# A change to a kernel

A Trainium2 kernel in raw Bass. Each change is traced through the code before it is run; then its result is given, and at the end why.

## The inputs

From the reference program:

~~~python
D_MODEL = 1024
BATCH = 1
SEQ = 512
DEPTH = 2
RW_HEADS = 8
RW_HEAD_DIM = 64
RW_WIDTH = RW_HEADS * RW_HEAD_DIM
RW_DECAY_RANK = 64
RW_ICLR_RANK = 64
RW_GATE_RANK = 128
RW_COLS = 3 * RW_WIDTH + RW_DECAY_RANK + RW_ICLR_RANK + RW_GATE_RANK
RW_GN_EPS = 64e-5
RET_HEADS = 4
RET_QK_DIM = 64
RET_V_DIM = 128
RET_QK_WIDTH = RET_HEADS * RET_QK_DIM
RET_V_WIDTH = RET_HEADS * RET_V_DIM
RET_COLS = 2 * RET_QK_WIDTH + 2 * RET_V_WIDTH
RET_CHUNK = 128
ROPE_BASE = 10000.0
SG_GROUPS = 4
SG_CHUNK = 128
SG_WIDTH = 512
SG_GROUP_DIM = SG_WIDTH // SG_GROUPS
SG_COLS = 2 * SG_WIDTH
N_BRANCH = 3
BRANCH_WIDTH = 512
GATE_COLS = N_BRANCH * D_MODEL
IN_COLS = RW_COLS + RET_COLS + SG_COLS + GATE_COLS
D_FF = 2816
CONV_WIDTH = 3
EPS = 1e-6
DEPTH_2 = 1
MEM_LEN = 256
HEAD_DIM = 64
CONV_CH = D_MODEL // 4
ATTN_HEADS = (3 * D_MODEL // 4) // HEAD_DIM
ATTN_WIDTH = ATTN_HEADS * HEAD_DIM
MIX_WIDTH = CONV_CH + ATTN_WIDTH
IN_WIDTH = 2 * CONV_CH + 3 * ATTN_WIDTH
MEM_HEADS = 4
def setup_inputs(seed=0):
    out = dict(first_inputs(seed))
    for name, value in second_inputs(seed + 1).items():
        if name != "x":
            out[name + "_2"] = value
    return out
def setup_inputs(seed=0):
    import zlib
    import numpy as np
    out = dict(_drawn_inputs(seed))
    spreads = {}
    factors = {'rw_w_up': 8.0,
     'rw_a0': 2.961,
     'rw_k_k': 3.79,
     'rw_k_a': 2.928,
     'rw_lnx_g': 2.936,
     'sg_ln_g': 3.261,
     'sg_ln_b': 5.347,
     'conv_ln_g_2': 3.464,
     'conv_ln_b_2': 4.935,
     'conv_out_g_2': 4.209,
     'xattn_norm_g_2': 8.0,
     'mem_norm_g_2': 8.0,
     'b_group_2': 26.408,
     'b_router_2': 58.08,
     'final_norm_g_2': 7.918,
     'moe_norm_g_2': 8.0}
    for name, (base, spread) in spreads.items():
        noise = np.random.default_rng([zlib.crc32(name.encode()), seed]).standard_normal(out[name].shape)
        drawn = base * np.exp(spread * noise) if base else spread * noise
        out[name] = __import__('jax').numpy.asarray(drawn.astype(out[name].dtype))
    for name, factor in factors.items():
        out[name] = (out[name] * factor).astype(out[name].dtype)
    return out
~~~

## The kernel

This version passes the check below. Parts that the changes do not touch are left out, as marked.

~~~python
from contextlib import ExitStack
import numpy as np
import concourse.bass as bass
from concourse import mybir
F32 = mybir.dt.float32
F32R = mybir.dt.float32r
ALU = mybir.AluOpType
ACT = mybir.ActivationFunctionType
AX = mybir.AxisListType
P = 128
D = 1024
S = 512
KD = D // P
DEPTH = 2
RW_W = 512
RW_T = 14
# ... lines 17 to 65 left out
    return ap.rearrange("p a b -> p (a b)")
class Named:
# ... lines 68 to 73 stand in the diff
    for s in sems["all"]:
        sync.sem_clear(s)
def sem_set(nc, ctx, prefix, names):
    named, every = {}, []
    for n in names.split():
        n, _, k = n.partition("*")
        made = [ctx.enter_context(nc.semaphore(f"{prefix}_{n}{i if k else ''}")) for i in range(int(k or 1))]
        named[n] = made if k else made[0]
        every += made
# ... lines 83 to 95 left out
class FrontWork:
    def __init__(self, nc, T, homes):
        def at(home, skip, name, *shape, dt=F32):
            return over(nc, home + skip * 1024, "front_" + name, *shape, dt=dt)
# ... lines 100 to 102 left out
        scaled = at(runs, 0, "scaled_a", 4, S), at(beta, 0, "scaled_b", 4, S)
        self.early_lo = lambda k: early_lo[k // 4][:, k % 4, :]
        self.scaled = lambda k: scaled[k // 4][:, k % 4, :]
# ... lines 106 to 125 left out
def front_phase(nc, T, f, stale, weights, layer, R, homes, y_ret, y_sg):
    p, nxt = R.p, T.sems["next"]
    jobs, half = 2 * FRONT_CHUNKS, KD // 2
    col = lambda name, j: T.lc[:, LCOLS[name][0] + j:LCOLS[name][0] + j + 1]
    B = FrontWork(nc, T, homes)
    qk, vt, g, u, v = B.qk, B.vt, B.g, y_sg, B.v
    def h_parts(n):
        if Z_JOBS <= n < EARLY_JOBS:
            return (lambda k: B.early_hi[:, k, :]), B.early_lo
        return (lambda k: T.h_hi[:, k, :]), (lambda k: T.h_lo[:, k, :])
# ... lines 136 to 142 stand in the diff
        def raw(c, t):
            s = c % 2
# ... lines 145 to 147 left out
        def split(w, c, t):
            if token_chunk(c):
                return w[:, t, :, :].rearrange("p k c -> p (k c)").rearrange("p (k c) -> p k c", k=half)
            return w[:, t, :, :]
# ... lines 152 to 154 left out
        def _(sync):
# ... lines 156 to 165 left out
            for c in range(2, FRONT_CHUNKS):
                sync.wait_ge(f["w_lo"], 2 * (c - 2) + 2)
                sync.dma_start(T.w[:, c % 2, 0:KD * 256], weights(FRONT_ORDER[c])).then_inc(f["w_full"][c % 2], 16)
# ... lines 169 to 179 left out
            sync.wait_ge(f["masks_loaded"], 16)
        @block.gpsimd
# ... lines 182 to 188 stand in the diff
                pool.wait_ge(f["centred"], m + 1)
                nc.gpsimd.tensor_tensor(v[:, m, :], v[:, m, :], B.rows[:, 0, :], ALU.mult).then_inc(f["scaled"], 1)
                pool.wait_ge(f["scaled"], m + 1)
# ... lines 192 to 204 left out
                    grow((n - 26) // 2)
        @block.tensor
# ... lines 207 to 213 stand in the diff
                    pe.wait_ge(f["early_hi"], KD)
                    pe.wait_ge(f["early_lo"], KD)
                for m in range(4):
# ... lines 217 to 219 left out
                    for lhs, w in ((h_hi, hi), (h_lo, hi), (h_hi, lo)):
                        if w is lo and m == 0:
                            pe.wait_ge(f["w_lo"], n + 1)
                        for k in range(half):
                            mm = nc.tensor.matmul(bank, lhs(half * t + k)[:, m * P:m * P + P], w[:, k, :],
                                                  start=t == 0 and m % 2 == 0 and k == 0 and lhs is h_hi and w is hi,
                                                  stop=t == 1 and m % 2 == 1 and k == half - 1 and w is lo)
                    if t == 1 and m == 1:
                        mm.then_inc(f["half"], 1)
                mm.then_inc(f["done"], 1)
# ... lines 230 to 247 stand in the diff
                pe.wait_ge(f["rotated"], 4)
                for jc in range(4):
# ... lines 250 to 253 left out
            def values(h):
# ... lines 255 to 259 left out
                for jc in range(4):
                    pe.wait_ge(f["decayed"], 4 * h + jc + 1)
                    mm = nc.tensor.matmul(T.ps[6][:, jc * P:S], vt[:, jc, h * P:h * P + P],
                                          B.sc[:, jc, 0:S - jc * P], start=(jc == 0), stop=(jc == 3),
                                          skip_group_check=True)
# ... lines 265 to 327 left out
        def _(act):
            def high(n):
                c, t = n // 2, n % 2
                if c < 2:
                    act.wait_ge(nxt["w_full"][c], 16)
                else:
                    act.wait_ge(f["w_full"][c % 2], 16 * (c // 2))
                nc.scalar.copy(split(w_hi, c, t), raw(c, t)).then_inc(f["w_hi"], 1)
# ... lines 336 to 363 left out
            def square(h):
                act.wait_ge(f["summed"], h + 1)
                nc.scalar.activation(B.ret_tmp[:, 1, :], T.ps[6][:, :], ACT.Square).then_inc(f["squared"], 1)
# ... lines 367 to 371 left out
            def low_rank():
                act.wait_ge(f["shifted"], 2)
                act.wait_ge(nxt["cols"], 16)
# ... lines 375 to 399 left out
            def take_rk(j):
                if j == 0:
# ... lines 402 to 409 stand in the diff
                if n == 8:
                    act.wait_ge(f["early_lo"], KD)
# ... lines 412 to 415 left out
                if n + 2 < jobs:
                    high(n + 2)
# ... lines 418 to 603 left out
def rwkv_chunk_phases(nc, T, pre, rec, R, home, fetch_first):
# ... lines 605 to 629 left out
    for c in range(NCH // 4):
# ... lines 631 to 743 left out
        with nc.Block() as block:
# ... lines 745 to 777 left out
            def _(act):
                for n, B, first, bank in steps:
                    right, u, change, y = T.ps[bank:bank + 4]
                    act.wait_ge(rec["right_done"], n + 1)
                    nc.scalar.copy(flat(Rs[:, :, :]), right[:, 0:PAIRS * C]).then_inc(rec["right_taken"], 1)
# ... lines 783 to 785 left out
                    nc.scalar.copy(R.y[:, :, chunk_tokens(4 * c + n)], y[:, 0:PAIRS * C].rearrange(
                        "p (j t) -> p j t", j=PAIRS)).then_inc(rec["y_taken"], 1)
            @block.vector
            def _(dve):
                for n, B, first, bank in steps:
# ... lines 791 to 798 left out
                                            ALU.mult).then_inc(rec["state_ready"], 1)
RWKV_PRE_SEMS = "turned turned_taken t1_done t1_taken lt_ready bt_ready dve products masked x_ready xt_ready step_done"
# ... lines 801 to 807 stand in the diff
def back_chunk(n):
    if n < OUTS:
# ... lines 810 to 817 left out
def back_fetch(T, sems, layer):
    def fetch(sync, c):
        s, full = c % 2, sems["w_full"][c % 2]
        if c < 12:
            part = pick(T.dram["w_merge"], layer, 4 * BACK_ORDER[c // 4] + c % 4)
            sync.dma_start(T.merge_first[:, :] if c == 0 else T.w[:, s, 0:12 * 256], part).then_inc(full, 16)
# ... lines 824 to 834 left out
class BackWork:
    def __init__(self, nc, home):
        def at(skip, name, *shape, dt=F32):
            return over(nc, home + int(skip * 1024), "back_" + name, *shape, dt=dt)
        self.y_hi, self.y_lo = at(24, "y_hi", 12, S, dt=F32R), at(0, "y_lo", 12, S, dt=F32R)
        self.merged, self.m_lo = at(52, "merged", KD, S), at(52, "m_lo", KD, S, dt=F32R)
        self.sq, self.up, self.rstd = at(70, "sq", PAIRS, S), at(86, "up", RW_W), at(124, "rstd", PAIRS, S)
        self.w_hi, self.w_lo = at(88, "w_hi", 2, KD, P, dt=F32R), at(96, "w_lo", 2, KD, P, dt=F32R)
        self.m_hi, self.sig = at(104, "m_hi", KD, S, dt=F32R), at(120, "sig", 2, S)
        self.made_hi, self.made_lo = at(0, "made_hi", FT, S, dt=F32R), at(44, "made_lo", FT, S, dt=F32R)
# ... lines 845 to 850 stand in the diff
    y_tiles = {0: slice(8, 12), 1: slice(0, 4), 2: slice(4, 8)}
    halves = (slice(0, S // 2), slice(S // 2, S))
    col = lambda name, j: T.lc[:, LCOLS[name][0] + j:LCOLS[name][0] + j + 1]
    fetch = back_fetch(T, f, layer)
    nxt = T.sems["next"]
    y_rw = R.y
    y = [part[:, k, :] for part in (y_ret, y_sg, y_rw) for k in range(4)]
    def raw(n):
        c = back_chunk(n)
        s = c % 2
        if n < OUTS:
            tile, branch = n // 2, n % 2
            k, cols = slice(KD, 12) if branch else slice(0, KD), slice((tile % 2) * P, (tile % 2) * P + P)
            w = T.w[:, s, 0:12 * 256] if c else T.merge_first
            return w.rearrange("p (k c) -> p k c", k=12)[:, k, cols]
# ... lines 866 to 877 left out
    def split(w, n):
        return w[:, n % 2, 0:depth(n), :]
    with nc.Block() as block:
        @block.sync
        def _(sync):
            clear(sync, stale)
            clear(sync, nxt)
            sync.dma_start(B.up[:, :], R.up()[:, 1, :]).then_inc(f["loaded"], 16)
            fetch(sync, 1)
            sync.wait_ge(f["w_full"][0], 16)
            fetch(sync, 2)
            for c in range(3, BACK_CHUNKS):
                sync.wait_ge(f["w_lo"], BACK_LAST[c - 2] + 1)
                fetch(sync, c)
                if c == 13:
                    sync.wait_ge(f["out_done"], PAIRS)
                    sync.dma_start(B.taps[:, :, :], T.dram["ffn_conv"][ds(layer, 1)].rearrange(
                        "l p j c -> p (l j) c")).then_inc(f["taps_loaded"], 16)
                    sync.dma_start(T.ng2[:, :], pick(T.dram["next_gains"], layer + 1)).then_inc(nxt["gains"], 16)
# ... lines 897 to 912 left out
        def _(pe):
# ... lines 914 to 931 left out
                passes(2 * i, T.ps[bank][:, :], *h_tiles, every, True, True).then_inc(f["done"], 1)
# ... lines 933 to 935 left out
                passes(2 * i + 1, T.ps[bank + 1][:, :], *tiles, every, True, True).then_inc(f["done"], 1)
# ... lines 937 to 953 left out
            def out_tile(m):
# ... lines 955 to 961 left out
                if m == 0:
# ... lines 963 to 966 left out
                    pe.wait_ge(f["w_lo"], n + 1)
# ... lines 968 to 975 left out
                    passes(n, T.ps[4 + m % 2][:, :], *m_tiles, every, True, True).then_inc(f["done"], 1)
            def up_first():
                pe.wait_ge(f["w_hi"], UPS + 1)
                for k in range(KD):
                    pe.wait_ge(f["u_hi"], k + 1)
                    nc.tensor.matmul(T.ps[0][:, :], B.w_hi[:, 0, k, :], h_hi[:, k, :], start=(k == 0), stop=False)
                pe.wait_ge(f["w_lo"], UPS + 1)
                for k in range(KD):
                    nc.tensor.matmul(T.ps[0][:, :], B.w_lo[:, 0, k, :], h_hi[:, k, :], start=False, stop=False)
                for k in range(KD):
                    pe.wait_ge(f["u_lo"], k + 1)
# ... lines 987 to 989 left out
            def up_tile(j, t):
                n = UPS + 2 * j + t
                if t == 0 and j >= 2:
                    pe.wait_ge(f["made"], j - 1)
                pe.wait_ge(f["w_hi"], n + 1)
                passes(n, T.ps[2 * (j % 2) + t][:, :], *h_tiles, every, True, True).then_inc(f["done"], 1)
            def down_part(m, q):
# ... lines 997 to 1000 left out
                if m == 0:
                    pe.wait_ge(f["made"], first_k + nk)
# ... lines 1003 to 1005 left out
            def sum_next(m):
                if m == KD - 2:
                    pe.wait_ge(f["sq_added"], KD - 2 + m)
# ... lines 1009 to 1015 stand in the diff
            for i in range(24):
# ... lines 1017 to 1023 left out
            pe.wait_ge(f["sq_added"], KD - 2)
            sum_squares(B.sq_sum, True)
            up_first()
            pe.wait_ge(f["x_squared"], KD)
            sum_squares(B.x_sq[:, 1, :], False)
# ... lines 1029 to 1032 left out
            for m in range(KD):
                for q in range(3):
# ... lines 1035 to 1040 stand in the diff
            def high(n):
                if n < BACK_JOBS:
                    c = back_chunk(n)
                    act.wait_ge(f["w_full"][c % 2], back_loaded(c))
                    nc.scalar.copy(split(B.w_hi, n), raw(n)).then_inc(f["w_hi"], 1)
            def high_y(tiles):
                for k in range(tiles.start, tiles.stop):
                    nc.scalar.copy(B.y_hi[:, k, :], y[k]).then_inc(f["y_hi"], 1)
            def squares():
                for j in range(PAIRS):
                    act.wait_ge(f["centred"], j + 1)
                    nc.scalar.activation(B.sq[:, j, :], y_rw[:, j, :], ACT.Square).then_inc(f["squared"], 1)
# ... lines 1053 to 1060 left out
            def high_m(m):
                act.wait_ge(f["added"], 16 + m + 1)
                nc.scalar.copy(B.m_hi[:, m, :], B.merged[:, m, :]).then_inc(f["m_hi"], 1)
            def square_x(m, n):
                act.wait_ge(f["x_added"], n + 1)
                if m >= 2:
# ... lines 1067 to 1073 stand in the diff
                    f["u_hi"], 1)
            high(0)
            high(1)
            high_y(y_tiles[1])
            for i in range(24):
                act.wait_ge(f["done"], 2 * i + 1)
                high(2 * i + 2)
# ... lines 1081 to 1086 left out
                high(2 * i + 3)
# ... lines 1088 to 1104 left out
            act.wait_ge(f["taps_loaded"], 16)
            for j in range(FT):
                s = j % 2
                for t in range(2):
                    act.wait_ge(f["done"], UPS + 2 * j + t + 1)
                    high(UPS + 2 * j + t + 2)
                    if t == 0 and j >= 2:
                        act.wait_ge(f["made"], j - 1)
                    act.wait_ge(f["scaled"], 2 * j + t + 1)
                    nc.scalar.activation(B.conv[:, 2 * s + t, :], B.un[:, 2 * s + t, :], ACT.Identity,
                                         bias=B.taps[:, j, 4 * t + 3:4 * t + 4],
                                         scale=B.taps[:, j, 4 * t + 2:4 * t + 3]).then_inc(
                                             (f["gate_taken"], f["val_taken"])[t], 1)
                act.wait_ge(f["conv_done"], j + 1)
                nc.scalar.activation(B.conv[:, 2 * s, :], B.conv[:, 2 * s, :], ACT.Silu).then_inc(f["silu_done"], 1)
            for m in range(KD):
# ... lines 1121 to 1126 stand in the diff
                nc.scalar.activation(h_hi[:, m, :], xT[:, m, :], ACT.Identity, scale=T.ng[:, m:m + 1]).then_inc(
                    f["z_hi"], 1)
                square_x(m, KD + m)
        @block.vector
        def _(dve):
            link = Chain(dve, f["clock"])
            def low_y(tiles, before):
                for n, k in enumerate(range(tiles.start, tiles.stop)):
                    dve.wait_ge(f["y_hi"], before + n + 1)
                    nc.vector.tensor_tensor(B.y_lo[:, k, :], y[k], B.y_hi[:, k, :].bitcast(F32),
                                            ALU.subtract).then_inc(f["y_lo"], 1)
# ... lines 1138 to 1165 left out
            def low_m(m):
                dve.wait_ge(f["m_hi"], m + 1)
                nc.vector.tensor_tensor(B.m_lo[:, m, :], B.merged[:, m, :], B.m_hi[:, m, :].bitcast(F32),
                                        ALU.subtract).then_inc(f["m_lo"], 1)
            def add_x(m, cols):
                nc.vector.tensor_tensor(xT[:, m, cols], xT[:, m, cols], T.ps[4 + m % 2][:, cols], ALU.add).then_inc(
# ... lines 1172 to 1181 stand in the diff
                    c, u = B.conv[:, 2 * s + t, :], B.un[:, 2 * s + t, :]
                    dve.wait_ge(f["done"], UPS + 2 * j + t + 1)
                    nc.vector.tensor_tensor(u, T.ps[2 * s + t][:, :], B.x_rstd[:, :], ALU.mult).then_inc(f["scaled"], 1)
                    tap = lambda q: B.taps[:, j, 4 * t + q:4 * t + q + 1]
                    dve.wait_ge(f["scaled"], 2 * j + t + 1)
                    dve.wait_ge((f["gate_taken"], f["val_taken"])[t], j + 1)
# ... lines 1188 to 1191 left out
                    if t == 0:
                        st.then_inc(f["conv_done"], 1)
                    else:
                        link(st)
                dve.wait_ge(f["silu_done"], j + 1)
                product, hi, lo = B.conv[:, 2 * s, :], B.made_hi[:, j, :], B.made_lo[:, j, :]
                link(nc.vector.tensor_tensor(product, product, B.conv[:, 2 * s + 1, :], ALU.mult))
                link(nc.vector.tensor_copy(hi, product))
                nc.vector.tensor_tensor(lo, product, hi.bitcast(F32), ALU.subtract).then_inc(f["made"], 1)
# ... lines 1201 to 1215 left out
            for m in range(KD):
                dve.wait_ge(f["done"], OUTS + m + 1)
                add_x(m, every)
                dve.wait_ge(f["u_hi"], m + 1)
                nc.vector.scalar_tensor_tensor(out=h_lo[:, m, :], in0=xT[:, m, :], scalar=gain[:, m:m + 1],
                                               in1=h_hi[:, m, :].bitcast(F32), op0=ALU.mult,
                                               op1=ALU.subtract).then_inc(f["u_lo"], 1)
# ... lines 1223 to 1225 left out
            dve.wait_ge(f["taps_loaded"], 16)
            for j in range(FT):
                convolve(j)
            dve.wait_ge(nxt["gains"], 16)
            nc.vector.tensor_tensor(T.ng[:, :], T.ng2[:, 0:KD], T.ng2[:, KD:2 * KD], ALU.mult).then_inc(
                f["gains_made"], 1)
            dve.wait_ge(f["gains_made"], 1)
            for m in range(KD):
                dve.wait_ge(f["done"], DOWNS + 3 * m + 3)
# ... lines 1235 to 1241 stand in the diff
    for first in range(0, P, 32):
        other = first ^ 32
        sync.dma_start(out[first:first + 32], x[other:other + 32]).then_inc(sem, 16)
# ... lines 1245 to 1249 left out
def next_home(nc):
    return -(-nc.sbuf_base // 32) * 32
def over(nc, home, name, *shape, dt=F32):
    return nc.alloc_sbuf_tensor_at(f"{name}_{nc.next_id()}", [P, *shape], dt, offset=home).ap()
def shared(nc, ctx, dram):
    def sb(name, *shape):
        return ctx.enter_context(nc.sbuf_tensor(name, [P, *shape], F32))
    T = Named()
    T.dram = dram
    T.xT = sb("xT", KD, S)
    T.hT_home = next_home(nc)
    T.hT = sb("hT", KD, S)
    T.w_home = next_home(nc)
    T.w = sb("w", 2, 12 * 256)
    T.ident, T.head_ones, T.ones = sb("ident", P), sb("head_ones", P), sb("ones", P)
    T.lc, T.scalars, T.g2 = sb("layer_cols", NLCOL), sb("scalars", 4), sb("gains2", NGCOL)
    T.ng = sb("next_gain", KD)
    T.eps = lambda e: T.scalars[:, (EPS, GN_EPS, LN_EPS).index(e):][:, 0:1]
    T.half_17ln2 = T.scalars[:, 3:4]
    T.ps = [ctx.enter_context(nc.psum_tensor(f"bank{i}", [P, 512], F32)) for i in range(8)]
    return T
def pick4(dram, i):
    return dram[ds(i, 1)].rearrange("l p a c -> p (l a) c")
def resident_parts(nc, ctx, T):
# ... lines 1274 to 1283 stand in the diff
        def _(sync):
            sync.dma_start(T.ng2[:, :], pick(T.dram["next_gains"], 0)).then_inc(T.sems["next"]["gains"], 16)
            for k in range(KD):
                sync.dma_start(T.xT[:, k, :], T.dram["xT"][:, k, :]).then_inc(sems["x_full"][k], 16)
# ... lines 1288 to 1290 left out
            for dst, src in loads:
                sync.dma_start(dst, src).then_inc(sems["loaded"], 16)
            for s in range(2):
                next_fetch(T, sync, 0, s)
            sync.wait_ge(sems["loaded"], 16 * len(loads))
        @block.gpsimd
        def _(pool):
            nc.gpsimd.memset(T.ones[:, :], 1.0).then_inc(sems["ones_ready"], 1)
            for k in range(1, KD, 2):
                pool.wait_ge(sems["x_full"][k], 16)
                nc.gpsimd.tensor_tensor(sq[:, k, :], T.xT[:, k, :], T.xT[:, k, :], ALU.mult).then_inc(
                    sems["squared_pool"], 1)
        @block.scalar
        def _(act):
            act.wait_ge(sems["gains_made"], 1)
            for k in range(KD):
                act.wait_ge(sems["x_full"][k], 16)
                nc.scalar.activation(T.h_hi[:, k, :], T.xT[:, k, :], ACT.Identity, scale=T.ng[:, k:k + 1]).then_inc(
# ... lines 1309 to 1320 stand in the diff
            nc.vector.tensor_tensor(T.ng[:, :], T.ng2[:, 0:KD], T.ng2[:, KD:2 * KD], ALU.mult).then_inc(
                sems["gains_made"], 1)
            dve.wait_ge(sems["gains_made"], 1)
# ... lines 1324 to 1330 stand in the diff
def layers(nc, ctx, T):
    ss = lambda prefix, names: sem_set(nc, ctx, prefix, names)
    back, start = ss("back", BACK_SEMS), ss("start", START_SEMS)
# ... lines 1334 to 1339 left out
    with nc.Fori(0, DEPTH) as layer:
        gain = lambda name: T.lc[:, LCOLS[name][0]:LCOLS[name][1]]
        w_in = lambda c: pick(d["w_in"], layer, c)
        with ExitStack() as rw:
            homes = []
            def keep(name, *shape):
                homes.append(next_home(nc))
                return rw.enter_context(nc.sbuf_tensor(name, [P, *shape], F32))
# ... lines 1348 to 1352 left out
            rw.enter_context(nc.sbuf_tensor("rw_gap", [P, S - PAIRS * NCH], F32))
# ... lines 1354 to 1364 left out
    T.after_layers = back
# ... lines 1366 to 1389 left out
        def at(skip, name, *shape, dt=F32):
            return over(nc, home + int(skip * 1024), "mid_" + name, *shape, dt=dt)
        self.w_hi, self.w_lo = at(0, "w_hi", 2, KD, P, dt=F32R), at(8, "w_lo", 2, KD, P, dt=F32R)
# ... lines 1393 to 1406 left out
        self.turns, self.x_sq, self.inv = at(44, "turns", S), at(46, "x_sq", 4, S), at(54, "inv", 2)
# ... lines 1408 to 1412 left out
class Routing:
    def __init__(self, nc, T, home):
        E, G = N_EXPERTS, N_GROUPS
        top = [home]
        def at(skip, name, *shape, dt=F32):
            return over(nc, home + int(skip * 1024), "moe_" + name, *shape, dt=dt)
        def then(name, *shape, dt=F32):
            made = over(nc, top[0], "moe_" + name, *shape, dt=dt)
# ... lines 1421 to 1423 left out
        self.h_hi, self.h_lo = at(80, "h_hi", 4, D, dt=F32R), at(96, "h_lo", 4, D, dt=F32R)
        self.xg, self.sq, self.sq_sum = at(112, "xg", 2, S), at(116, "sq", 2, S), at(120, "sq_sum", S)
# ... lines 1426 to 1429 left out
        self.before, self.slots = then("before", P), then("slots", SLOTS)
# ... lines 1431 to 1453 left out
def mid_phase(nc, T, f, stale, home, M, moe):
    B = MidWork(nc, T, home)
# ... lines 1456 to 1458 left out
    xT, half = T.xT, KD // 2
    z_hi, z_lo = T.h_hi, T.h_lo
# ... lines 1461 to 1465 left out
    def raw(n):
        c, t = n // 2, n % 2
        if c in MID_TOKENS:
# ... lines 1469 to 1474 stand in the diff
    def mem_lo(k):
        return B.mem_lo[k // 4][:, k % 4, :]
# ... lines 1477 to 1487 left out
    with nc.Block() as block:
        @block.sync
        def _(sync):
            clear(sync, stale)
            def fetch(c):
                sync.dma_start(T.w[:, c % 2, 0:KD * 256], pick(T.dram["w_mid"], c)).then_inc(f["w_full"][c % 2], 16)
# ... lines 1494 to 1498 left out
            for c in range(2, MID_CHUNKS):
                sync.wait_ge(f["w_lo"], 2 * (c - 2) + 2)
# ... lines 1501 to 1519 left out
            fetch_down(sync, T, moe, M, 0)
# ... lines 1521 to 1527 stand in the diff
                pool.wait_ge(f["sq_ready"], k + 1)
                if k == 0:
                    nc.gpsimd.tensor_copy(M.sq_sum[:, :], M.sq[:, 0, :]).then_inc(f["sq_added"], 1)
                else:
                    pool.wait_ge(f["sq_added"], k)
                    nc.gpsimd.tensor_tensor(M.sq_sum[:, :], M.sq_sum[:, :], M.sq[:, k % 2, :], ALU.add).then_inc(
                        f["sq_added"], 1)
# ... lines 1535 to 1554 left out
        def _(pe):
            def columns(n, bank, hi, lo, ks, start, stop):
                first, last = ks[0], ks[-1]
                for k in ks:
                    nc.tensor.matmul(bank, B.w_hi[:, n % 2, k, :], hi(k), start=start and k == first, stop=False)
                for k in ks:
                    nc.tensor.matmul(bank, B.w_hi[:, n % 2, k, :], lo(k), start=False, stop=False)
                pe.wait_ge(f["w_lo"], n + 1)
                for k in ks:
                    mm = nc.tensor.matmul(bank, B.w_lo[:, n % 2, k, :], hi(k), start=False, stop=stop and k == last)
                return mm
            def feature_job(n, hi, lo, width=S, hook=None, late_hook=None):
# ... lines 1567 to 1597 stand in the diff
                    if t == 0 and o == 0:
                        pe.wait_ge(f["took"][b], c)
                    for lhs, w in ((hi_of, hi), (lo_of, hi), (hi_of, lo)):
                        if w is lo and m == 0:
                            pe.wait_ge(f["w_lo"], n + 1)
                        for k in range(half):
                            mm = nc.tensor.matmul(bank, lhs(half * t + k)[:, m * P:m * P + P], w[:, k, :],
                                                  start=t == 0 and o == 0 and k == 0 and lhs is hi_of and w is hi,
                                                  stop=t == 1 and k == half - 1 and w is lo
                                                  and (o == 1 or tiles == 2))
                mm.then_inc(f["done"], 1)
            def out_job(n):
# ... lines 1610 to 1616 stand in the diff
                    pe.wait_ge(f["conv_hi"], 2)
                    pe.wait_ge(f["conv_lo"], 2)
                    pe.wait_ge(f["swung_act"], 4 * ATT_PAIRS)
                    pe.wait_ge(f["swung_dve"], 4 * ATT_PAIRS)
                columns(n, T.ps[t][:, :], hi, lo, range(2, KD), True, True)
                columns(n, T.ps[2 + t][:, :], hi, lo, range(2), True, True).then_inc(f["done"], 1)
            def sum_x(k):
                pe.wait_ge(f["x_squared"], k + 1)
                nc.tensor.matmul(T.ps[3][:, :], T.ones[:, :], B.x_sq[:, k % 4, :], start=(k == 0),
# ... lines 1626 to 1717 left out
            def cross_scores(h):
                first = 2 + 2 * (h % 2)
# ... lines 1720 to 1724 left out
                for m in range(4):
                    for e in range(2):
                        mm = nc.tensor.matmul(T.ps[first + m // 2][:, (m % 2) * MEM_LEN:(m % 2 + 1) * MEM_LEN],
                                              B.q[:, 2 * h + e, m * P:m * P + P], B.mem_k[:, 2 * h + e, :],
                                              start=(e == 0 and m % 2 == 0), stop=(e == 1 and m % 2 == 1),
                                              skip_group_check=True)
# ... lines 1731 to 1810 left out
                between(n)
            def out_part(n, ks):
# ... lines 1813 to 1819 stand in the diff
            out_part(CROSS_OUT, range(4))
            cross_scores(3)
# ... lines 1822 to 1845 left out
            def turn_logits():
# ... lines 1847 to 1850 left out
                pe.wait_ge(f["sq_added"], last)
# ... lines 1852 to 1868 left out
            def rank():
                pe.wait_ge(f["chosen_ready"], 1)
                pe.wait_ge(f["took"][1], MID_CHUNKS)
                nc.tensor.matmul(T.ps[1][:, 0:4 * E], M.before[:, :], flat(M.chosen[:, :, :]), start=True, stop=False,
                                 skip_group_check=True)
# ... lines 1874 to 1897 left out
        def _(act):
            def high(n):
                if n < MID_JOBS:
                    c = n // 2
                    if c < 2:
                        act.wait_ge(T.sems["next"]["w_full"][c], 16)
                    else:
                        act.wait_ge(f["w_full"][c % 2], 16 * (c // 2))
                    nc.scalar.copy(split(B.w_hi, n), raw(n)).then_inc(f["w_hi"], 1)
# ... lines 1907 to 1951 left out
            def take_swung(g, u):
                for j in (0, 2):
                    act.wait_ge(f["swung"], 8 * g + 4 * u + j + 1)
                    nc.scalar.copy(B.pT[:, u, j, :], T.ps[2 + j][:, :]).then_inc(f["swung_act"], 1)
            def put(g):
                act.wait_ge(f["summed"], g + 1)
                if g < 3:
                    nc.scalar.copy(B.a[:, g, :], T.ps[6][:, :]).then_inc(f["a_kept"], 1)
# ... lines 1960 to 1964 left out
                square = B.sq if g else B.a_sum
                nc.scalar.activation(square[:, :], T.ps[6][:, :], ACT.Square).then_inc(f["a_squared"], 1)
# ... lines 1967 to 1977 left out
            def cross_take(h):
                act.wait_ge(f["x_swung"], 2 * h + 1)
                nc.scalar.copy(B.x_pT[:, h % 2, 0, :], T.ps[6][:, :]).then_inc(f["x_swung_act"], 1)
            def cross_high(h):
                for e in range(2):
                    act.wait_ge(f["x_out"], 2 * h + e + 1)
                    nc.scalar.copy(T.h_hi[:, 2 * h + e, :], T.ps[2 + 2 * (h % 2) + e][:, :]).then_inc(f["o_hi"], 1)
            def weigh_tile(k):
                act.wait_ge(f["took"][k % 2], (CROSS_OUT + k) // 2 + 1)
                if k < last:
# ... lines 1988 to 1990 left out
                    nc.scalar.activation(M.xg[:, k % 2, :], xT[:, k, :], ACT.Identity,
                                         scale=gain("moe_norm_g_2", k)).then_inc(f["xg_ready"], 1)
                if k >= 2:
                    act.wait_ge(f["sq_added"], k - 1)
                nc.scalar.activation(M.sq[:, k % 2, :], xT[:, k, :], ACT.Square).then_inc(f["sq_ready"], 1)
            def high_tile(k):
# ... lines 1997 to 2004 stand in the diff
                act.wait_ge(f["done"], n + 1)
                high(n + 2)
# ... lines 2007 to 2024 left out
                if n == 5:
                    act.wait_ge(f["r_turned"], 1)
                    nc.scalar.copy(B.r_col[:, :], T.ps[5][:, 0:4]).then_inc(f["r_taken"], 1)
# ... lines 2028 to 2031 left out
                if n == 7:
                    act.wait_ge(f["mem_turned"], 1)
                    nc.scalar.copy(B.rm_col[:, :], T.ps[5][:, 0:2]).then_inc(f["mem_taken"], 1)
# ... lines 2035 to 2387 left out
                    dve.sem_inc(f["conv_done"], 1)
# ... lines 2389 to 2425 left out
def experts_phase(nc, T, sems, stale, M, quads, first_quad, first=False):
# ... lines 2427 to 2438 left out
        def in_loop(eng, n, first=0):
# ... lines 2440 to 2541 left out
                pe.wait_ge(sems["x_squared"], k + 1)
# ... lines 2543 to 2557 left out
                pe.wait_ge(sems["made"], g + 1)
# ... lines 2559 to 2620 left out
                                     scale=slot_gate[:, s, 2 * b + 1:2 * b + 2]).then_inc(sems["silu_done"], 1)
# ... lines 2622 to 2659 left out
                                sems["x_squared"], 1)
# ... lines 2661 to 2668 left out
                dve.wait_ge(sems["silu_done"], g + 1)
                nc.vector.scalar_tensor_tensor(out=mid[:, :], in0=up_banks[1][:, :],
                                               scalar=slot_gate[:, s, 2 * b + 1:2 * b + 2], in1=sil[:, :],
                                               op0=ALU.mult, op1=ALU.mult).then_inc(sems["made"], 1)
# ... lines 2673 to 2753 left out
                                               in1=root[:, :], op0=ALU.mult, op1=ALU.mult).then_inc(sems["scaled"], 1)
# ... lines 2755 to 2757 left out
                sync.wait_ge(sems["scaled"], k + 1)
                sync.dma_start(out[:, k, :], T.hT[:, k, :]).then_inc(sems["done"], 16)
            clear(sync, stale)
            sync.wait_ge(sems["done"], 16 * KD)
            clear(sync, sems)
def block_two(nc, T, out):
    stored = T.sems["stored"]
    gain = lambda name: T.g2[:, GCOLS[name][0]:GCOLS[name][1]]
    with ExitStack() as ctx:
        mid, moe = sem_set(nc, ctx, "mid", MID_SEMS), sem_set(nc, ctx, "moe", MOE_SEMS)
        home = next_home(nc)
        ctx.enter_context(nc.sbuf_tensor("mid_rest", [P, 134 * 256 - 64], F32))
# ... lines 2770 to 2788 left out
        T = shared(nc, ctx, dram)
        T.sems = shared_sems(nc, ctx)
# ... lines 2791 to 2833 left out
def layout(a):
# ... lines 2835 to 2849 left out
    first = np.arange(RW_T, RW_T + 20)
    order = np.concatenate([first[:12], [12, 13], first[12:], [4, 0, 5, 1, 6, 2, 7, 3, 8, 9, 10, 11]])
    cols = (order[:, None] * P + np.arange(P)[None, :]).reshape(-1)
# ... lines 2853 to 2895 left out
def kernel(**inputs):
# ... lines 2897 to 2900 left out
    dram = {name[3:]: nc.dram_tensor(name, a.shape, mybir.dt.from_np(a.dtype), kind="ExternalInput").ap()
# ... lines 2902 to 2906 left out
~~~

## The check

Each version is built for the chip and then run in the instruction-level simulator with its race detector on. The run must end, and the outputs must be finite and agree with the reference within bounds. A version can fail by a data race, a semaphore race, a deadlock, NaN or inf, wrong values, a read of memory that it has not written, or a refusal by the build. The simulator fills memory that was never written with NaN and refuses most reads of bytes that still belong to an earlier tile.

## Change 1, to the kernel above

~~~diff
--- before.py
+++ after.py
@@ -68,6 +68,18 @@
     pass
 def next_fetch(T, sync, which, s):
     sync.dma_start(T.w[:, s, 0:KD * 256], pick(T.dram["next_w"], which, s)).then_inc(T.sems["next"]["w_full"][s], 16)
+def next_high(nc, T, act, t):
+    act.wait_ge(T.sems["next"]["w_full"][0], 16)
+    raw = T.w[:, 0, 0:KD * 256].rearrange("p (k c) -> p k c", k=KD)[:, :, t * P:t * P + P]
+    nc.scalar.copy(T.next_hi[:, t, :, :], raw).then_inc(T.sems["next"]["w_hi"], 1)
+NEXT_READY = 7
+def next_products(nc, T, pe, z_hi, z_lo):
+    pe.wait_ge(T.sems["next"]["w_hi"], 1)
+    for parts, ready in ((T.h_hi, z_hi), (T.h_lo, z_lo)):
+        for k in range(NEXT_READY):
+            pe.wait_ge(ready, k + 1)
+            nc.tensor.matmul(T.ps[0][:, :], T.next_hi[:, 0, k, :], parts[:, k, :], start=k == 0 and parts is T.h_hi,
+                             stop=False, skip_group_check=True)
 def next_cols(T, sync, which):
     sync.dma_start(T.lc[:, :], pick(T.dram["layer_cols"], which)).then_inc(T.sems["next"]["cols"], 16)
 def clear(sync, sems):
@@ -136,7 +148,9 @@
     with ExitStack() as ctx:
         def part(name, *shape, dt=F32):
             return ctx.enter_context(nc.sbuf_tensor(f"front_{name}", [P, *shape], dt))
-        w_hi, w_lo = part("w_hi", 2, KD, P, dt=F32R), part("w_lo", 2, KD, P, dt=F32R)
+        assert next_home(nc) == T.next_hi_home
+        part("w_hi_home", 2, KD, P)
+        w_hi, w_lo = T.next_hi, part("w_lo", 2, KD, P, dt=F32R)
         stats, mv, sg_rstd = part("stats", 4, 6), part("mv", 4, 2), part("sg_rstd", 4)
         one_less_ka, mean128 = part("one_less_ka", 4), part("mean128", P)
         block = ctx.enter_context(nc.Block())
@@ -182,7 +196,8 @@
         def _(pool):
             def low(n):
                 c, t = n // 2, n % 2
-                pool.wait_ge(f["w_hi"], n + 1)
+                if n >= 2:
+                    pool.wait_ge(f["w_hi"], n - 1)
                 nc.gpsimd.tensor_tensor(split(w_lo, c, t), raw(c, t), split(w_hi, c, t).bitcast(F32),
                                         ALU.subtract).then_inc(f["w_lo"], 1)
             def scale_tokens(m):
@@ -207,7 +222,8 @@
         def _(pe):
             def tokens_job(n):
                 c, t = n // 2, n % 2
-                pe.wait_ge(f["w_hi"], n + 1)
+                if n >= 2:
+                    pe.wait_ge(f["w_hi"], n - 1)
                 hi, lo = split(w_hi, c, t), split(w_lo, c, t)
                 h_hi, h_lo = h_parts(n)
                 if n == Z_JOBS:
@@ -230,18 +246,23 @@
             def feature_job(n):
                 c, t = n // 2, n % 2
                 pe.wait_ge(f["took"][t], c)
-                pe.wait_ge(f["w_hi"], n + 1)
+                if n >= 2:
+                    pe.wait_ge(f["w_hi"], n - 1)
                 h_hi, h_lo = h_parts(n)
                 if n == EARLY_JOBS:
                     pe.wait_ge(f["copied_hi"], KD)
                     pe.wait_ge(f["copied_lo"], KD)
-                for k in range(KD):
-                    nc.tensor.matmul(T.ps[t][:, :], w_hi[:, t, k, :], h_hi(k), start=(k == 0), stop=False)
-                for k in range(KD):
-                    nc.tensor.matmul(T.ps[t][:, :], w_hi[:, t, k, :], h_lo(k), start=False, stop=False)
+                todo = range(NEXT_READY if n == 0 else 0, KD)
+                for k in todo:
+                    nc.tensor.matmul(T.ps[t][:, :], w_hi[:, t, k, :], h_hi(k), start=(k == 0), stop=False,
+                                     skip_group_check=n == 0)
+                for k in todo:
+                    nc.tensor.matmul(T.ps[t][:, :], w_hi[:, t, k, :], h_lo(k), start=False, stop=False,
+                                     skip_group_check=n == 0)
                 pe.wait_ge(f["w_lo"], n + 1)
                 for k in range(KD):
-                    mm = nc.tensor.matmul(T.ps[t][:, :], w_lo[:, t, k, :], h_hi(k), start=False, stop=(k == KD - 1))
+                    mm = nc.tensor.matmul(T.ps[t][:, :], w_lo[:, t, k, :], h_hi(k), start=False, stop=(k == KD - 1),
+                                          skip_group_check=n == 0)
                 mm.then_inc(f["done"], 1)
             def scores(h):
                 q = slice(64 * (h % 2), 64 * (h % 2) + 64)
@@ -402,8 +423,6 @@
                     act.wait_ge(f["mixed"], SG_GROUPS)
                 act.wait_ge(f["rk_summed"], j + 1)
                 nc.scalar.copy(R.bonus[:, j, :], T.ps[7][:, :]).then_inc(f["rk_taken"], 1)
-            high(0)
-            high(1)
             rsqrt(act, f["r_rooted"], 0, B.r[:, :], T.ps[6][:, :], 1.0 / D, T.eps(EPS))
             for n in range(jobs):
                 c, t = n // 2, n % 2
@@ -801,7 +820,7 @@
 RWKV_REC_SEMS = "right_done right_taken u_done u_taken change_done y_done y_taken state_ready dve"
 BACK_SEMS = ("w_full*2 w_hi w_lo done clock loaded mean_done centred squared var_done rooted gate_done out_done "
              "y_hi y_lo sig_done added m_hi m_lo x_added x_squared sq_added x_summed norm_rooted "
-             "u_hi u_lo scaled taps_loaded gate_taken val_taken conv_done silu_done made gains_made z_hi")
+             "u_hi u_lo scaled taps_loaded gate_taken val_taken conv_done silu_done made gains_made z_hi z_lo")
 BACK_ORDER = (1, 2, 0)
 GATES, OUTS, UPS, DOWNS, BACK_JOBS = 0, 48, 56, 100, 124
 DOWN_PARTS = ((0, 8), (8, 8), (16, FT - 16))
@@ -845,6 +864,7 @@
         self.x_rstd, self.un, self.x_sq = at(104, "x_rstd", S), at(106, "un", 4, S), at(120, "x_sq", 2, S)
         self.conv, self.taps = at(124, "conv", 4, S), at(132, "taps", FT, 8)
         self.sq_sum = self.conv[:, 0, :]
+        self.next_sq = at(106, "next_sq", 2, S)
 def back_phase(nc, T, f, stale, layer, R, y_ret, y_sg, home, gain):
     B = BackWork(nc, home)
     xT, h_hi, h_lo = T.xT, T.h_hi, T.h_lo
@@ -1009,7 +1029,7 @@
                     x = B.sq_sum
                 else:
                     pe.wait_ge(f["x_squared"], KD + m + 1)
-                    x = B.x_sq[:, m % 2, :]
+                    x = B.next_sq[:, m % 2, :]
                 nc.tensor.matmul(T.ps[6][:, :], T.ones[:, :], x, start=(m == KD - 2),
                                  stop=(m == KD - 1)).then_inc(f["x_summed"], 1)
             means()
@@ -1035,6 +1055,7 @@
                     down_part(m, q)
                     if m == KD - 1 and q == 0:
                         sum_next(m - 1)
+            next_products(nc, T, pe, f["z_hi"], f["z_lo"])
             sum_next(KD - 1)
         @block.scalar
         def _(act):
@@ -1067,7 +1088,8 @@
                     act.wait_ge(f["sq_added"], (KD - 2) * (n > m) + max(1, m - 2))
                 elif n > m:
                     act.wait_ge(f["x_summed"], 2)
-                nc.scalar.activation(B.x_sq[:, m % 2, :], xT[:, m, :], ACT.Square).then_inc(f["x_squared"], 1)
+                square = B.next_sq if n > m else B.x_sq
+                nc.scalar.activation(square[:, m % 2, :], xT[:, m, :], ACT.Square).then_inc(f["x_squared"], 1)
             def high_u(m):
                 act.wait_ge(f["x_added"], m + 1)
                 nc.scalar.activation(h_hi[:, m, :], xT[:, m, :], ACT.Identity, scale=gain[:, m:m + 1]).then_inc(
@@ -1121,6 +1143,8 @@
                 for q in range(3):
                     act.wait_ge(f["done"], DOWNS + 3 * m + q + 1)
                     high(DOWNS + 3 * m + q + 2)
+                    if m == KD - 1 and q < 2:
+                        next_high(nc, T, act, q)
                 act.wait_ge(f["x_added"], KD + m + 1)
                 if m == 0:
                     act.wait_ge(f["gains_made"], 1)
@@ -1172,10 +1196,11 @@
                     f["x_added"], 1)
             def add_square(m, n):
                 dve.wait_ge(f["x_squared"], n + 1)
-                first = B.x_sq[:, 0, :] if m == 1 else B.sq_sum
+                square = B.next_sq if n > m else B.x_sq
+                first = square[:, 0, :] if m == 1 else B.sq_sum
                 if m > 1:
                     dve.wait_ge(f["sq_added"], m - 1 + (KD - 2) * (n > m))
-                nc.vector.tensor_tensor(B.sq_sum, first, B.x_sq[:, m % 2, :], ALU.add).then_inc(f["sq_added"], 1)
+                nc.vector.tensor_tensor(B.sq_sum, first, square[:, m % 2, :], ALU.add).then_inc(f["sq_added"], 1)
             def convolve(j):
                 s = j % 2
                 for t in range(2):
@@ -1235,7 +1260,8 @@
                 add_x(m, every)
                 dve.wait_ge(f["z_hi"], m + 1)
                 nc.vector.scalar_tensor_tensor(out=h_lo[:, m, :], in0=xT[:, m, :], scalar=T.ng[:, m:m + 1],
-                                               in1=h_hi[:, m, :].bitcast(F32), op0=ALU.mult, op1=ALU.subtract)
+                                               in1=h_hi[:, m, :].bitcast(F32), op0=ALU.mult,
+                                               op1=ALU.subtract).then_inc(f["z_lo"], 1)
                 if 1 <= m <= KD - 2:
                     add_square(m, KD + m)
 def swap_halves(sync, out, x, sem):
@@ -1274,10 +1300,12 @@
     T.h_hi = over(nc, T.hT_home, "h_hi", KD, S, dt=F32R)
     T.h_lo = ctx.enter_context(nc.sbuf_tensor(f"h_lo_{nc.next_id()}", [P, KD, S], F32R))
     T.ng2 = over(nc, next_home(nc) + 133 * 1024, "next_gains", 2 * KD)
+    T.next_hi_home = next_home(nc) + 114 * 1024
+    T.next_hi = over(nc, T.next_hi_home, "next_hi", 2, KD, P, dt=F32R)
 def shared_sems(nc, ctx):
     return {name: sem_set(nc, ctx, name, names) for name, names in (
-        ("stored", "done scaled"), ("next", "w_full*2 cols gains"))}
-START_SEMS = "x_full*8 loaded ones_ready gains_made z_hi squared_act squared_pool"
+        ("stored", "done scaled"), ("next", "w_full*2 cols gains w_hi"))}
+START_SEMS = "x_full*8 loaded ones_ready gains_made z_hi z_lo squared_act squared_pool"
 def start_phase(nc, T, sems):
     with nc.sbuf_tensor([P, KD, S], F32) as sq, nc.Block() as block:
         @block.sync
@@ -1309,12 +1337,15 @@
                     sems["z_hi"], 1)
                 if k % 2 == 0:
                     nc.scalar.activation(sq[:, k, :], T.xT[:, k, :], ACT.Square).then_inc(sems["squared_act"], 1)
+            for t in range(2):
+                next_high(nc, T, act, t)
         @block.tensor
         def _(pe):
             pe.wait_ge(sems["ones_ready"], 1)
             for k in range(KD):
                 pe.wait_ge((sems["squared_act"], sems["squared_pool"])[k % 2], k // 2 + 1)
                 nc.tensor.matmul(T.ps[6][:, :], T.ones[:, :], sq[:, k, :], start=(k == 0), stop=(k == KD - 1))
+            next_products(nc, T, pe, sems["z_hi"], sems["z_lo"])
         @block.vector
         def _(dve):
             dve.wait_ge(T.sems["next"]["gains"], 16)
@@ -1324,7 +1355,8 @@
             for k in range(KD):
                 dve.wait_ge(sems["z_hi"], k + 1)
                 nc.vector.scalar_tensor_tensor(out=T.h_lo[:, k, :], in0=T.xT[:, k, :], scalar=T.ng[:, k:k + 1],
-                                               in1=T.h_hi[:, k, :].bitcast(F32), op0=ALU.mult, op1=ALU.subtract)
+                                               in1=T.h_hi[:, k, :].bitcast(F32), op0=ALU.mult,
+                                               op1=ALU.subtract).then_inc(sems["z_lo"], 1)
 def block_one(nc, T):
     with ExitStack() as ctx:
         layers(nc, ctx, T)
@@ -1469,6 +1501,8 @@
             return T.w[:, c % 2, t * half * 256:(t + 1) * half * 256].rearrange("p (k c) -> p k c", k=half)
         return T.w[:, c % 2, 0:KD * 256].rearrange("p (k c) -> p k c", k=KD)[:, :, t * P:t * P + P]
     def split(w, n):
+        if n < 2 and w is B.w_hi:
+            return T.next_hi[:, n, :, :]
         if n // 2 in MID_TOKENS:
             return w[:, n % 2, :, :].rearrange("p k c -> p (k c)").rearrange("p (k c) -> p k c", k=half)
         return w[:, n % 2, :, :]
@@ -1521,7 +1555,8 @@
         @block.gpsimd
         def _(pool):
             def low(n):
-                pool.wait_ge(f["w_hi"], n + 1)
+                if n >= 2:
+                    pool.wait_ge(f["w_hi"], n - 1)
                 nc.gpsimd.tensor_tensor(split(B.w_lo, n), raw(n), split(B.w_hi, n).bitcast(F32),
                                         ALU.subtract).then_inc(f["w_lo"], 1)
             def add_tile(k):
@@ -1567,31 +1602,34 @@
                 c, t = n // 2, n % 2
                 bank = T.ps[t][:, 0:width]
                 pe.wait_ge(f["took"][t], c)
-                pe.wait_ge(f["w_hi"], n + 1)
-                for k in range(KD):
+                if n >= 2:
+                    pe.wait_ge(f["w_hi"], n - 1)
+                w, todo = split(B.w_hi, n), range(NEXT_READY if n == 0 else 0, KD)
+                for k in todo:
                     if n == MEM_K and k == 0:
                         pe.wait_ge(f["mem_hi"], KD)
                     if n == CROSS:
                         pe.wait_ge(f["zx_hi"], k + 1)
-                    nc.tensor.matmul(bank, B.w_hi[:, t, k, :], hi(k), start=(k == 0), stop=False)
+                    nc.tensor.matmul(bank, w[:, k, :], hi(k), start=(k == 0), stop=False, skip_group_check=n == 0)
                 if hook is not None:
                     hook()
-                for k in range(KD):
+                for k in todo:
                     if n == MEM_K and k == 0:
                         pe.wait_ge(f["mem_lo"], KD)
                     if n == CROSS:
                         pe.wait_ge(f["zx_lo"], k + 1)
-                    nc.tensor.matmul(bank, B.w_hi[:, t, k, :], lo(k), start=False, stop=False)
+                    nc.tensor.matmul(bank, w[:, k, :], lo(k), start=False, stop=False, skip_group_check=n == 0)
                 if late_hook is not None:
                     late_hook()
                 pe.wait_ge(f["w_lo"], n + 1)
                 for k in range(KD):
-                    mm = nc.tensor.matmul(bank, B.w_lo[:, t, k, :], hi(k), start=False, stop=(k == KD - 1))
+                    mm = nc.tensor.matmul(bank, B.w_lo[:, t, k, :], hi(k), start=False, stop=(k == KD - 1),
+                                          skip_group_check=n == 0)
                 mm.then_inc(f["done"], 1)
             def tokens_job(n, tiles, hi_of, lo_of):
                 c, t = n // 2, n % 2
                 hi, lo = split(B.w_hi, n), split(B.w_lo, n)
-                pe.wait_ge(f["w_hi"], n + 1)
+                pe.wait_ge(f["w_hi"], n - 1)
                 for m in range(tiles):
                     b, o = (m // 2, m % 2) if tiles == 4 else (m, 0)
                     bank = T.ps[b][:, o * 256:o * 256 + 256]
@@ -1610,7 +1648,7 @@
                 t = n % 2
                 hi, lo = (lambda k: T.h_hi[:, k, :]), (lambda k: T.h_lo[:, k, :])
                 pe.wait_ge(f["took"][t], n // 2)
-                pe.wait_ge(f["w_hi"], n + 1)
+                pe.wait_ge(f["w_hi"], n - 1)
                 if n == OUT_2:
                     pe.wait_ge(f["a_hi"], ATT_PAIRS)
                     pe.wait_ge(f["a_lo"], ATT_PAIRS)
@@ -1813,7 +1851,7 @@
                 c, t = n // 2, n % 2
                 if ks[0] == 0:
                     pe.wait_ge(f["took"][t], c)
-                    pe.wait_ge(f["w_hi"], n + 1)
+                    pe.wait_ge(f["w_hi"], n - 1)
                 pe.wait_ge(f["o_hi"], ks[-1] + 1)
                 pe.wait_ge(f["o_lo"], ks[-1] + 1)
                 return columns(n, T.ps[t][:, :], *o, ks, ks[0] == 0, ks[-1] == KD - 1)
@@ -1997,8 +2035,6 @@
                 act.wait_ge(f["tile_turned"], k + 1)
                 nc.scalar.copy(M.tile(M.h_hi, k), T.ps[2 + k % 3][:, :].rearrange("p (m c) -> p m c", m=4)).then_inc(
                     f["tile_hi"], 1)
-            high(0)
-            high(1)
             square_x(0)
             square_x(1)
             for n in range(MID_JOBS):
~~~

### Trace

1. The diff, in order:
   - `next_high` copies T.w slot 0 into `T.next_hi[:, t]` and increments next `w_hi`. `next_products` runs seven hi and seven lo matmuls into `T.ps[0]`.
   - Front: `w_hi` becomes `T.next_hi`, with an address assert. Pool `low`, `tokens_job` and `feature_job` wait for `n - 1`, guarded by `n >= 2`. Job 0 does only k=7 of the hi passes. `high(0)` and `high(1)` go.
   - Back: semaphore `z_lo`, new `next_sq` at 106 KiB, calls of `next_products` and `next_high`, `square_x`/`add_square` choose their buffer, and DVE increments `z_lo`.
   - `resident_parts`: `next_hi` at base + 114 KiB. Semaphores: next `w_hi`, start `z_lo`.
   - Start: both helpers called, `z_lo` incremented.
   - Mid: `split` redirects n<2 to `next_hi`, waits are lowered by two, job 0 is shortened, and `high(0)`, `high(1)` go.

2. Back addresses in KiB. `next_hi` is 2*8*128*4 = 8192 bytes, so 114 to 122. w_hi is 88-96, w_lo 96-104, m_hi 104-120, x_rstd 104-106, un 106-114, x_sq 120-124, sig 120-124, conv 124-132, taps from 132 to about 132.7. `ng2` at base + 133 fits the same base. Does `next_hi` hit live data? Of the buffers just listed, it overlaps m_hi, sig (gates), and x_sq slot 0. The first `next_high` in back comes after ACT's `wait_ge(f["done"], DOWNS + 21 + 1)`. Down matmuls wait on `made`, whose DVE increments follow the earlier `add_square` reads. m_hi's PE readers completed before those matmuls on an engine whose matmuls finish in order. un ends exactly at 114. No live overlap.

3. `next_sq` is 106-110, on top of un slots 0 and 1. ACT writes it after `x_added >= KD + m + 1`. For m=0 that follows the last `convolve`, whose chain to `made` 22 precedes the down result used by `add_x(0)`. ACT's own un reads fed `silu_done` and hence `made`. Second-round reuse: m=2 and m=3 wait `sq_added >= 7`, the m=1 add that reads slots 0 and 1. m=6 waits 10, the m=4 add; m=7 waits 11, the m=5 add. `sum_next(7)` reads slot 1 after `x_squared` 16. `sq_sum` is conv slot 0 at 124, disjoint. Every rotation is covered.

4. Is there a deadlock at the end of back? ACT at m=7, q=0 calls `high(100+21+0+2)` = `high(123)`, the last job, before `next_high(0)`. Its wait on next `w_full[0]` needs a sync fetch whose latest raw consumer is job 120. The fetch lines themselves are left out, but that copy is already issued. PE has issued all down parts and `sum_next(6)` before waiting on next `w_hi`. z_hi 7 and z_lo 7 need only m=0..6. `sum_next(7)` needs ACT's square at m=7, which needs x_added 16 from completed down work. No printed cycle.

5. Can PE's `wait_ge(next w_hi, 1)` be met by a stale 2? Start leaves 2. `clear(sync, nxt)` runs before the fetches in back, `fetch(sync, 1)` first, and PE reaches the new wait only after jobs whose weights came through those fetches. So the clear precedes the wait by w_full, ACT, f w_hi, PE. The next layer repeats it: 2, clear, 1, 2. `next_products` uses only slot 0, which the first increment covers. `z_lo` joins the start and back sets, so it is in their `all` lists.

6. Bank 0 in back: up tiles with even j use banks 0 and 1; j=20 was last, read by DVE before `made` 21. All down parts have waited beyond that by the end. `add_x` reads banks 4 and 5, `sum_next` uses 6. In start, only bank 6 is otherwise printed. No collision.

7. Accumulation: the first matmul with k=0 on `T.h_hi` has start true, clearing bank 0's bits; the other thirteen have start false. Job 0 then has todo = range(7, 8), start false, and adds hi and lo for k=7, then w_lo for all eight with stop at k=7. Sum: hi*hi 8, hi*lo 8, lo*hi 8, complete. The Trainium skill's PSUM page says bits and data persist, with adds where bits are set. Could another matmul enter bank 0 before job 0? Some first PE lines in front and mid are left out; the printed squares use banks 6 and 3.

8. Front counts. `high(2)` is now increment 1, and job 2 waits 2-1 = 1. A middle job 20 waits 19, the nineteenth increment, `high(20)`. The last, jobs-1, waits jobs-2, exactly the total of jobs-2 copies. Jobs 0 and 1 read `next_hi` written in the earlier block. Pool's raw T.w slot 0 read was ordered through `w_hi`; now ACT's `w_full[0] >= 16` wait in the preceding block and the block end cover it. For slot reuse, done n+1 implies PE waited `w_lo` n+1, so Pool had read w_hi n. Sync's refetch after `w_lo` 2 is safe because the high copies ended earlier.

9. Does the chunk 0 view match? `next_high` uses p k c with a t*P slice, the feature view. `feature_job` has the n==0 code in both phases, and `split` redirects n<2 before the token test. The front assert on `next_home(nc) == T.next_hi_home` depends on allocations that are left out. `w_hi_home` reserves the same 8 KiB, leaving later parts where they were.

10. Mid: `high(2)` writes `B.w_hi` slot 0, job 2 waits 1, and `low` likewise. `tokens_job`, `out_job` and `out_part` lack the guard but their jobs lie past 2. `columns` still names `B.w_hi[:, n % 2]`; its printed users are output jobs. Question: does mid write 114-122 before jobs 0 and 1 finish? Routing's xg 112-116, sq 116-120 and sq_sum 120-122 sit there, if its home is the same. Their writer `weigh_tile` waits for `took` of CROSS_OUT jobs, far later. MidWork lines 1393-1406 are partly left out, so its memory operands cannot be placed. On printed lines nothing collides.

11. Types: `next_hi` and the h tiles are F32R, written by ACT and DVE; Pool reads SBUF only. The rows are whole-tile accesses. Three semaphores are added, and the total cannot be formed.

12. Nothing printed fails. The riskiest new access is the `next_hi` write over old m_hi and x_sq space, closed by the `done` wait at DOWNS + 22; behind it stands the use of the same bytes in mid, where the layout is partly unseen. The forecast is a pass.

Verdict before the run: it passes the check (chance of passing: 77 in 100).

### Result

The version passed the check. It also gave the right result on a Trainium2 chip.

## Why change 1 passed

A near version failed with a data race:

~~~text
RaceCondition: Single-core race (core 0)
WRITE(back_x_sq_4788_4789) without proper synchronization with prior op READ(back_m_hi_4776_4777) which is PE instruction #3602, but this WRITE is only synchronized with PE instructions through #3584.
Prior Instruction I-6478 :  PE Matmult out=[dt.float32@bank5_set:[[512, 128], [1, 512]]] in=[dt.float32r@back_m_hi_4776_4777_set+512:[[4096, 128], [1, 512]], dt.float32r@back_w_lo_4774_4775_set+1152:[[2048, 128], [1, 128]]] start_tensor_calc=False stop_tensor_calc=False tile_size=(128, 128) tile_position=(0, 0) 
[cut]
~~~

From that version to this one:

~~~diff
--- before.py
+++ after.py
@@ -862,7 +862,8 @@
         self.m_hi, self.sig = at(104, "m_hi", KD, S, dt=F32R), at(120, "sig", 2, S)
         self.made_hi, self.made_lo = at(0, "made_hi", FT, S, dt=F32R), at(44, "made_lo", FT, S, dt=F32R)
-        self.x_rstd, self.un, self.x_sq = at(104, "x_rstd", S), at(106, "un", 4, S), at(106, "x_sq", 2, S)
+        self.x_rstd, self.un, self.x_sq = at(104, "x_rstd", S), at(106, "un", 4, S), at(120, "x_sq", 2, S)
         self.conv, self.taps = at(124, "conv", 4, S), at(132, "taps", FT, 8)
         self.sq_sum = self.conv[:, 0, :]
+        self.next_sq = at(106, "next_sq", 2, S)
 def back_phase(nc, T, f, stale, layer, R, y_ret, y_sg, home, gain):
     B = BackWork(nc, home)
@@ -1029,5 +1030,5 @@
                 else:
                     pe.wait_ge(f["x_squared"], KD + m + 1)
-                    x = B.x_sq[:, m % 2, :]
+                    x = B.next_sq[:, m % 2, :]
                 nc.tensor.matmul(T.ps[6][:, :], T.ones[:, :], x, start=(m == KD - 2),
                                  stop=(m == KD - 1)).then_inc(f["x_summed"], 1)
@@ -1088,5 +1089,6 @@
                 elif n > m:
                     act.wait_ge(f["x_summed"], 2)
-                nc.scalar.activation(B.x_sq[:, m % 2, :], xT[:, m, :], ACT.Square).then_inc(f["x_squared"], 1)
+                square = B.next_sq if n > m else B.x_sq
+                nc.scalar.activation(square[:, m % 2, :], xT[:, m, :], ACT.Square).then_inc(f["x_squared"], 1)
             def high_u(m):
                 act.wait_ge(f["x_added"], m + 1)
@@ -1195,8 +1197,9 @@
             def add_square(m, n):
                 dve.wait_ge(f["x_squared"], n + 1)
-                first = B.x_sq[:, 0, :] if m == 1 else B.sq_sum
+                square = B.next_sq if n > m else B.x_sq
+                first = square[:, 0, :] if m == 1 else B.sq_sum
                 if m > 1:
                     dve.wait_ge(f["sq_added"], m - 1 + (KD - 2) * (n > m))
-                nc.vector.tensor_tensor(B.sq_sum, first, B.x_sq[:, m % 2, :], ALU.add).then_inc(f["sq_added"], 1)
+                nc.vector.tensor_tensor(B.sq_sum, first, square[:, m % 2, :], ALU.add).then_inc(f["sq_added"], 1)
             def convolve(j):
                 s = j % 2
~~~

The tightest place is the scratch for squares in back. `next_hi` takes 114 to 122 KiB, which overlaps slot 0 of `x_sq` at 120 to 124. The near version therefore put all squares at 106.

That suits the second round, but the first round runs while out tiles still read `m_hi`, which covers 104 to 120. For tiles 0 and 1 of that round ACT's `square_x` waits only for `x_added`, so its square of tile 0 is ordered after out tile 0 and not after the next one. The message shows this: `back_x_sq` is written with PE known only through #3584, while #3602 reads `back_m_hi` at +512 elements. That is 2 KiB past 104, exactly `x_sq` slot 0 at 106. Bank 5 fits an odd out tile, likely tile 1.

This version keeps `at(120, "x_sq", 2, S)`, starting where `m_hi` ends. `square = B.next_sq if n > m else B.x_sq` sends only the second round to 106 to 110. By then `x_added >= KD + m + 1` follows down work that needed `made`, so the `m_hi` and `un` readers are finished. The deciding rule, from code and message: within one Block, an engine's write under another name for the same bytes needs a wait or an explicit drain covering every old reader.

The trace in hindsight. The forecast was right. Step 3 carries most of it: the second-round addresses, and the `sq_added` waits of 7, 10 and 11, recount correctly. Step 2 lists `m_hi` at 104-120 and `x_sq` at 120-124 but never tests the first-round squares against `m_hi`, the near version's fault; Step 12 names only the `next_hi` write as riskiest.

Step 10 is false in "Their writer `weigh_tile`" for `sq_sum`: Pool writes it with `nc.gpsimd.tensor_copy(M.sq_sum[:, :], ...)` after `sq_ready`, still late.

Steps 2, 4, 7, 9 and 10 rest partly on left-out lines: the common base, the `next_fetch` waits, bank 0's first use, the front assert, and MidWork's layout. The build settles the assert; the simulator pass shows no race reported in the others, and the chip run separately gave the right result.

To carry over. When a scratch buffer used in two rounds is moved to make room for an early prefetch, test its new bytes against the live readers of each round separately, since the wait that covers the later round may not cover the earlier one.
